# A change to a kernel

A Trainium2 kernel in Tile for eight cores. Each change is traced through the code before it is run; then its result is given, and at the end why.

## The inputs

From the reference program:

~~~python
D_MODEL = 1024
BATCH = 1
SEQ = 512
DEPTH = 2
N_MIXERS = 2
PLE_DIM = 256
ATT_HEADS = 16
ATT_HEAD_DIM = 64
ATT_WIDTH = ATT_HEADS * ATT_HEAD_DIM
QUERY_BLOCK = 128
REC_HEADS = 8
REC_KEY_DIM = 128
REC_VAL_DIM = 128
REC_WIDTH = REC_HEADS * REC_KEY_DIM
REC_VWIDTH = REC_HEADS * REC_VAL_DIM
CHUNK = 64
N_ATT_LAYERS = (DEPTH + 1) // 2
N_REC_LAYERS = DEPTH // 2
EPS = 1e-6
DEPTH_2 = 1
HEAD_DIM = 64
N_HEADS_A = 8
N_HEADS_B = 8
WIDTH_A = N_HEADS_A * HEAD_DIM
WIDTH_B = N_HEADS_B * HEAD_DIM
ROPE_DIM = HEAD_DIM // 4
ROPE_THETA = 500000.0
IDX_HEADS = 8
IDX_DIM = 64
TOPK_MAX = 256
BLOCK_Q = 128
D_FF = 4 * D_MODEL
IN_SPLITS = (WIDTH_A, WIDTH_A, WIDTH_A,
             WIDTH_B, WIDTH_B, WIDTH_B,
             IDX_HEADS * IDX_DIM, IDX_DIM,
             IDX_HEADS,
             D_MODEL, D_MODEL)
IN_COLS = sum(IN_SPLITS)
_drawn_inputs = setup_float32
def setup_float32(seed=0):
    out = dict(first_inputs(seed))
    for name, value in second_inputs(seed + 1).items():
        if name != "x":
            out[name + "_2"] = value
    return out
def setup_float32(seed=0):
    import zlib
    import numpy as np
    out = dict(_drawn_inputs(seed))
    spreads = {}
    factors = {'b_ada_2': 4.807, 'g_post_mix_2': 3.677, 'g_pre_ffn_2': 3.712, 'g_post_ffn_2': 3.82}
    for name, (base, spread) in spreads.items():
        noise = np.random.default_rng([zlib.crc32(name.encode()), seed]).standard_normal(out[name].shape)
        drawn = base * np.exp(spread * noise) if base else spread * noise
        out[name] = __import__('jax').numpy.asarray(drawn.astype(out[name].dtype))
    for name, factor in factors.items():
        out[name] = (out[name] * factor).astype(out[name].dtype)
    return out
def setup_inputs():
    return {k: jnp.asarray(v).astype(jnp.bfloat16) for k, v in setup_float32(0).items()}
~~~

## The kernel

This version passes the check below. Parts that the changes do not touch are left out, as marked.

~~~python
import math
import numpy as np
import ml_dtypes
import concourse.bass as bass
from concourse import mybir
BF = mybir.dt.bfloat16
F32 = mybir.dt.float32
H16 = mybir.dt.float16
ALU = mybir.AluOpType
ACT = mybir.ActivationFunctionType
AX = mybir.AxisListType
ALL = ("core_a", "core_b", "hbm")
GROUPS = [list(range(8))]
NEG = -30000.0
def input_shard_spec():
    return {
        "p": (None, None, ALL, None),
        "att_b_f": (None, ALL),
        "rec_lb": (None, ALL),
        "w_ada_2": (None, None, ALL),
        "b_ada_2": (None, ALL),
        "w_ff1_2": (None, None, ALL),
        "w_ff2_2": (None, ALL, None),
    }
def host_consts():
    p = np.arange(128)[:, None]
    f = np.arange(128)[None, :]
    blocks = {}
    blocks["ident"] = (p == f) * 1.0
    blocks["diagneg"] = np.where(f > p, NEG, 0.0)
    blocks["trineg"] = np.where(p >= f, -1.0, 0.0)
    blocks["negones"] = np.full((128, 128), -1.0)
    blocks["strict01"] = (p < f) * 1.0
    blocks["diagnegT"] = np.where(p >= f, NEG, 0.0)
    f64 = np.arange(64)[None, :]
    blocks["causT"] = ((p % 64) <= f64) * 1.0
    blocks["j64"] = ((p % 64) == f64) * 1.0
# ... lines 38 to 48 stand in the diff
        off[k] = (o, v.shape[1])
# ... lines 50 to 56 stand in the diff
    cos, sin = np.cos(ang), np.sin(ang)
    ropen = np.concatenate([cos, sin], 1).astype(np.float32)
    ropet = np.concatenate([np.concatenate([cos.T, cos.T], 0), np.concatenate([-sin.T, sin.T], 0)], 1).astype(np.float32)
    q = np.arange(512)[:, None]
    k = np.arange(512)[None, :]
    caus = np.where(k > q, -1e30, 0.0).astype(ml_dtypes.bfloat16)
    return off, c16, c32, ropen, ropet, caus
E40 = math.exp(40.0)
E80 = math.exp(80.0)
ROUNDS = 7
def topk_consts():
    up = (np.arange(128) >= 64).astype(np.float64)
    sgn = np.stack([np.ones(128), -np.ones(128)], 1)
    tgt = np.stack([np.full(128, 127.5), np.full(128, -257.5)], 1)
    offs, step = [], []
    for r in range(ROUNDS):
        s = 5.0 ** -(r + 1)
        offs += [(1 + up) * s, -(3 + up) * s]
        step.append(np.full(128, s))
    sstep = [m * s for s in step for m in (1, -1)]
    return None, np.concatenate([sgn, tgt, np.stack(offs + step + sstep, 1)], 1).astype(np.float32)
def kernel(tc, ins, outs):
    from contextlib import ExitStack
    with ExitStack() as st:
        k = Kern(tc.nc, tc, ins, outs, st)
        with tc.manual_schedule():
            k.build()
class Coll:
    def __init__(self, tc, shared, sems):
        self.ctx = tc.collective(replica_groups=GROUPS, shared_outs=shared, sems=sems)
        self.cc = self.ctx.__enter__()
        self.i = 0
    def send(self, dst, src, repeat=None, rearrange=None, acquire=None):
        sem = self.cc.sems[self.i]
        self.i += 1
        kw = {"repeat": repeat} if repeat else {"rearrange": rearrange}
        inc = self.cc.remote_dma_broadcast_einops(dst, src, remote_sem=sem, **kw)
        return (sem, inc, [dst if acquire is None else acquire])
    def close(self, waits):
        for sem, inc, acq in waits:
            self.cc.wait_inc(sem, inc, acquire=acq)
        self.ctx.__exit__(None, None, None)
class Kern:
    def __init__(self, nc, tc, ins, outs, st):
        self.nc, self.tc, self.ins, self.outs = nc, tc, ins, outs
# ... lines 102 to 113 left out
    def bank(self, b, shape=(128, 512), dt=F32):
        return self.ps.tile(list(shape), dt, name=self.nm(f"b{b}"), tag=f"b{b}")
    def tmp(self, shape, dt, tag, bufs=None):
        return self.tp.tile(list(shape), dt, name=self.nm(tag), tag=tag, bufs=bufs)
    def act_t(self, shape, dt, name, tag=None):
        return self.ap.tile(list(shape), dt, name=self.nm(name), tag=tag or name)
    def const(self, shape, dt, name):
        return self.cp.tile(list(shape), dt, name=name)
    def stt(self, out, in0, scalar, in1, op0, op1, **kw):
        return self.nc.vector.scalar_tensor_tensor(out, in0, scalar, in1, op0, op1, **kw)
    def dep(self, a, b, why):
        self.tc.add_manual_dep(a.ins, b.ins.name, mybir.DependencyInfo(mybir.DependencyClass.Sync, mybir.DependencyReason.DATA), reason=why)
    def ld(self, out, in_, eng=None, **kw):
        d = (eng or self.nc.sync).dma_start(out=out, in_=in_, **kw)
        nb = 1
        for x in out.shape:
            nb *= x
        nb *= 4 if out.dtype == F32 else 2
        tot = nb
        for old, b in reversed(self.hist):
            tot += b
            if tot > 1300000:
                self.dep(d, old, "load window")
                break
        if self.gate_ins is not None:
            self.dep(d, self.gate_ins, "load gate")
            self.gate_ins = None
        self.hist.append((d, nb))
        return d
    def gate(self, inst):
        self.gate_ins = inst
    def bc_rows(self, src_row, name, tag=None):
        t = self.cp.tile([128, 512], BF, name=self.nm(name), tag=tag or name)
        for h in range(2):
            self.ld(t[h * 64:(h + 1) * 64, :], src_row[h * 512:(h + 1) * 512].partition_broadcast(64))
        return t
    def load_full(self, src, name, tag):
        t = self.wp.tile([128, 8, 1024], BF, name=self.nm(name), tag=tag)
        v = src.rearrange("(k p) c -> p k c", p=128)
        for s in range(4):
            self.ld(t[:, 2 * s:2 * s + 2, :], v[:, 2 * s:2 * s + 2, :])
        return t
    def warm(self, n, bank=7):
        t = self.bank(bank)
        for _ in range(n):
            self.nc.tensor.matmul(t[:], lhsT=self.C["ident"], rhs=self.t16[:, 0:512], start=True, stop=True)
    def rstd_of(self, cols, bank, extra=None):
        nc = self.nc
        pm = self.bank(bank, (128, 1))
        for i, c in enumerate(cols):
            nc.tensor.matmul(pm[:], lhsT=self.jf, rhs=c, start=(i == 0), stop=(i == len(cols) - 1))
        m = self.tmp([128, 1], F32, "msq")
        nc.vector.tensor_scalar(m[:], pm[:], 1e-6, None, ALU.add)
# ... lines 167 to 169 left out
    def sumsq(self, src, ss):
        junk = self.tmp([128, 512], BF, "junk", bufs=1)
        return self.nc.scalar.activation(junk[:, 0:src.shape[-1]], src, ACT.Square, accum_out=ss)
    def pairs(self, out, lhsT_of, rhs_of, ks, first=True, last=True):
        ks = list(ks)
        for n, k in enumerate(ks):
            for h in range(2):
                self.nc.tensor.matmul(out[h * 64:(h + 1) * 64, :], lhsT=lhsT_of(k), rhs=rhs_of(k, h), start=(first and n == 0), stop=(last and n == len(ks) - 1))
    def proj_T(self, U, w_of, out, m=128, ks=range(8)):
        for k in ks:
            self.nc.tensor.matmul(out[0:m, :], lhsT=w_of(k), rhs=U[:, k, :], start=(k == 0), stop=(k == 7))
    def proj_N(self, U, w_of, out, js=range(4)):
        for j in js:
            for k in range(8):
                self.nc.tensor.matmul(out[:, j, :], lhsT=U[:, k, j * 128:(j + 1) * 128], rhs=w_of(k), start=(k == 0), stop=(k == 7))
    def open_ag(self, name):
        U = self.act_t([128, 8, 512], H16, name, tag=name[:2])
        v = U[:].rearrange("p k (r t) -> p k r t", r=8)
        return U, v
    def norm_T_dg(self, u16, r, banks, name):
        nc = self.nc
        dg = self.tmp([128, 128], H16, "dg")
        nc.vector.tensor_scalar(dg[:], self.C["ident"], r[:], None, ALU.mult)
        uT = self.act_t([128, 8, 64], H16, name, tag="uT")
        for h in range(2):
            pt = self.bank(banks[h], (128, 4, 64))
            for j in range(4):
                nc.tensor.matmul(pt[:, j], lhsT=u16[:, j * 128:(j + 1) * 128], rhs=dg[:, h * 64:(h + 1) * 64], start=True, stop=True)
            if h == 0:
                nc.vector.tensor_copy(uT[:, 0:4, :], pt[:])
            else:
                e = nc.scalar.copy(uT[:, 4:8, :], pt[:])
        return uT, e
    def start(self):
        nc, ins, cp = self.nc, self.ins, self.cp
        off, c16, c32, ropen, ropet, caus = host_consts()
        d16 = nc.inline_tensor(c16, name="c16tab")
        d32 = nc.inline_tensor(c32, name="c32tab")
        tc32, tk32 = topk_consts()
        dk = nc.inline_tensor(tk32, name="tktab")
        self.dram_tabs = (nc.inline_tensor(ropen, name="ropen"), nc.inline_tensor(ropet.astype(np.float16), name="ropet"), nc.inline_tensor(caus, name="caus"), dk)
        self.xf = self.wp.tile([128, 4, 1024], BF, name="xf", tag="wC")
        xv = ins["x"][0].rearrange("(a p) c -> p a c", p=128)
        self.t16 = self.const([128, c16.shape[1]], H16, "t16")
        self.ld(self.xf[:, 0], xv[:, 0])
        nc.scalar.dma_start(out=self.t16[:, 0:128], in_=d16[:, 0:128])
        nc.scalar.preload_act_table_set("natural_log_exp_and_others")
        for a in range(1, 4):
            self.ld(self.xf[:, a], xv[:, a])
        self.C = {k: self.t16[:, o:o + w] for k, (o, w) in off.items()}
        gT0 = self.const([128, 8], BF, "gT0")
        self.ld(gT0[:], ins["norm_pre"][0].rearrange("(k p) -> p k", p=128), allow_slow_non_contiguous=True)
        self.gT0b = gT0
        self.pid = nc.sync.partition_id()
        self.mhalf = self.const([128, 1], F32, "mhalf")
        nc.gpsimd.memset(self.mhalf[:], -0.5)
# ... lines 226 to 242 stand in the diff
        ssa = self.tmp([128, 4], F32, "ssa", bufs=1)
        ssd = self.tmp([128, 4], F32, "ssd", bufs=1)
        ms = self.tmp([128, 4], F32, "ms0", bufs=1)
        r = self.tmp([128, 4], F32, "r0", bufs=1)
# ... lines 247 to 289 stand in the diff
        for j in js:
            self.ld(self.w0[:, j], wa[:, :, bass.ds(self.pid * 128 + j * 1024, 128)])
    def softmax_front(self, S, n, last=None):
        nc = self.nc
        nm = self.tmp([128, 1], F32, "nmax", bufs=4)
        nc.vector.tensor_reduce(nm[:], S[:, 0:n], AX.X, ALU.max, negate=True)
        P = self.tmp([128, 512], H16, "P", bufs=3)
        den = self.tmp([128, 1], F32, "den", bufs=4)
        nc.scalar.activation(P[:, 0:n], S[:, 0:n], ACT.Exp, bias=nm[:], accum_out=den[:])
        return P, den
    def softmax_mid(self, P, den, nb, bank):
        nc = self.nc
        rden = self.tmp([128, 1], F32, "rden", bufs=4)
        nc.vector.reciprocal(rden[:], den[:])
        dg = self.tmp([128, 128], H16, "dg")
        nc.vector.tensor_scalar(dg[:], self.C["ident"], rden[:], None, ALU.mult)
        pt = self.bank(bank, (128, 4, 128))
        for kb in range(nb):
            nc.tensor.matmul(pt[:, kb, :], lhsT=P[:, kb * 128:(kb + 1) * 128], rhs=dg[:], start=True, stop=True)
        return pt
    def softmax_evac(self, pt, nb, on_act=True):
        PT = self.tmp([128, 4, 128], H16, "PT", bufs=3)
        if on_act:
            self.nc.scalar.copy(PT[:, 0:nb, :], pt[:, 0:nb, :])
# ... lines 314 to 316 left out
    def plain_T(self, src16, bank, name, tag):
        nc = self.nc
        pt = self.bank(bank, (128, 4, 2, 64), H16)
        for j in range(4):
            nc.tensor.transpose(pt[:, j], src16[:, j * 128:(j + 1) * 128], self.C["ident"])
        hT = self.act_t([128, 8, 64], H16, name, tag=tag)
        nc.vector.tensor_copy(hT[:, 0:4, :], pt[:, :, 0, :])
        nc.scalar.copy(hT[:, 4:8, :], pt[:, :, 1, :])
        return hT
    def ple_load(self, l):
        pn = self.tmp([64, 256], BF, "pn", bufs=1)
        self.ld(pn[:], self.ins["p"][l, 0, :, :])
        w = self.wp.tile([128, 2, 1024], BF, name=self.nm("wproj"), tag="wproj")
        self.ld(w[:], self.ins["ple_w_proj"][l].rearrange("(k p) c -> p k c", p=128))
        return pn, w
    def ple_pre(self, pn, w, b1, b2):
# ... lines 333 to 336 left out
        for k in range(2):
            nc.tensor.transpose(pt[:, k, :], ph[:, k * 128:(k + 1) * 128], self.C["ident"][0:64, 0:64])
# ... lines 339 to 343 left out
        nc.scalar.mul(pp[:], ps[:], 0.5)
        return pp
    def post(self, yT, wo, wg, gpost, pp, h, hTp, gpre, name, mid=None, mid2=None):
# ... lines 347 to 350 left out
        py = self.bank(1)
        self.pairs(py, lambda k: yT[:, k, :], lambda k, hh: wo[:, k, hh * 512:(hh + 1) * 512], range(8))
        t16 = self.tmp([128, 512], H16, "t16", bufs=1)
        hT = self.act_t([128, 2, 4, 64], H16, "tT", tag="hT")
        pg = self.bank(4)
        pts = []
        hgate(0)
        hgate(1)
        for e in range(2):
            sl = slice(e * 256, e * 256 + 256)
            nc.vector.tensor_tensor(t16[:, sl], py[:, sl], gpost[:, sl], ALU.mult)
            pt = self.bank(2 + e, (128, 2, 2, 64), H16)
            for j in range(2):
                nc.tensor.transpose(pt[:, j], t16[:, (2 * e + j) * 128:(2 * e + j + 1) * 128], self.C["ident"])
            pts.append(pt)
            hgate(2 + e)
        nc.vector.tensor_copy(hT[:, :, 0:2, :], pts[0][:].rearrange("p j h t -> p h j t"))
        ss = self.tmp([128, 1], F32, "ss")
        self.sumsq(py[:], ss[:])
        nc.scalar.copy(hT[:, :, 2:4, :], pts[1][:].rearrange("p j h t -> p h j t"))
        hTf = hT[:].rearrange("p h j t -> p (h j) t")
        gm = lambda ks, **kw: self.pairs(pg, lambda k: hTf[:, k, :], lambda k, hh: wg[:, k, hh * 512:(hh + 1) * 512], ks, **kw)
# ... lines 373 to 376 left out
        nc.scalar.copy(hg[:], ph[:])
# ... lines 378 to 380 left out
        self.stt(yn[:], py[:], r[:], gpost[:], ALU.mult, ALU.mult)
        h1 = self.tmp([128, 512], F32, "h1", bufs=1)
        nc.gpsimd.tensor_tensor(h1[:], yn[:], h[:], ALU.add)
# ... lines 384 to 387 left out
        u16 = self.tmp([128, 512], H16, "u16", bufs=1)
        sss = []
        S = [slice(0, 256), slice(256, 512)]
        for e in range(2):
            self.stt(pre[:, S[e]], pg[:, S[e]], r[:], hg[:, S[e]], ALU.mult, ALU.add)
            nc.scalar.activation(th[:, S[e]], pre[:, S[e]], ACT.Tanh, scale=0.5)
        for e in range(2):
            self.stt(t2[:, S[e]], th[:, S[e]], 1.0, pp[:, S[e]], ALU.add, ALU.mult)
        for e in range(2):
            nc.vector.tensor_tensor(h2[:, S[e]], h1[:, S[e]], t2[:, S[e]], ALU.add)
            s = self.tmp([128, 1], F32, "ss2", bufs=4)
            self.sumsq(h2[:, S[e]], s[:])
            sss.append(s[:])
        for e in range(2):
            if gpre is not None:
                nc.vector.tensor_tensor(u16[:, S[e]], h2[:, S[e]], gpre[:, S[e]], ALU.mult)
            else:
                nc.vector.tensor_copy(u16[:, S[e]], h2[:, S[e]])
        r2 = self.rstd_of(sss, 5)
        if mid2:
            mid2()
        return h2, u16, r2
# ... lines 410 to 437 stand in the diff
            i, hd = units[t]
            n = (i + 1) * 128
# ... lines 440 to 446 stand in the diff
        vN = self.act_t([128, 4, 128], H16, "vN")
        gs = self.act_t([128, 512], F32, "gs")
        po = [None, None]
        for t in range(11):
            if t < 8:
                fr[t] = self.softmax_front(Ss[t], (units[t][0] + 1) * 128)
            if 0 <= t - 1 < 8:
                pt[t - 1] = self.softmax_mid(*fr[t - 1], units[t - 1][0] + 1, (7, 0)[t % 2])
            if t == 2:
                nc.vector.tensor_copy(vN[:], pv[:])
            if 3 <= t + 3 < 8 and t + 3 > 2:
                emit_S(t + 3)
            if 0 <= t - 2 < 8:
                PT[t - 2] = self.softmax_evac(pt[t - 2], units[t - 2][0] + 1, on_act=(t % 2 == 1))
            if t < 4:
                self.proj_T(U, lambda k: w[:, 3, k, :], pg, ks=[2 * t, 2 * t + 1])
            if t == 4:
                th = self.tmp([128, 512], F32, "th", bufs=2)
                nc.scalar.activation(th[:], pg[:], ACT.Tanh, scale=0.5)
                self.stt(gs[:], th[:], 1.0, pg[:], ALU.add, ALU.mult)
            if t >= 3:
# ... lines 468 to 476 stand in the diff
        return po, gs
    def hgrn(self, U):
        nc, C = self.nc, self.C
        w = self.w1
        pf, pq, pg, pi = self.bank(0), self.bank(1), self.bank(2), self.bank(3, (128, 4, 128))
        lo, hi = range(4), range(4, 8)
        wj = lambda j: (lambda k: w[:, j, k, :])
        self.proj_T(U, wj(1), pf, ks=lo)
        self.proj_T(U, wj(0), pq, ks=lo)
        self.proj_T(U, wj(1), pf, ks=hi)
        self.proj_T(U, wj(0), pq, ks=hi)
        self.proj_N(U, wj(2), pi)
        self.proj_T(U, wj(3), pg)
        H = [slice(0, 256), slice(256, 512)]
        ef = self.tmp([128, 512], F32, "g0", bufs=1)
        l1 = self.tmp([128, 512], F32, "g1", bufs=1)
        l2 = self.tmp([128, 512], F32, "g2", bufs=1)
        B = self.tmp([128, 8, 64], F32, "g3", bufs=1)
        Bf = B[:].rearrange("p a b -> p (a b)")
        sg = self.tmp([128, 512], F32, "th", bufs=2)
        kk = self.tmp([128, 512], F32, "t2", bufs=1)
# ... lines 498 to 505 left out
        A, V = nc.scalar, nc.vector
        for e in range(2):
            A.activation(ef[:, H[e]], pf[:, H[e]], ACT.Exp, scale=-1.0)
            V.tensor_scalar(ef[:, H[e]], ef[:, H[e]], E40, None, ALU.min)
        for e in range(2):
            A.activation(l1[:, H[e]], ef[:, H[e]], ACT.Ln, scale=self.lb1[:], bias=1.0)
            A.activation(l2[:, H[e]], ef[:, H[e]], ACT.Ln, bias=1.0)
        dr = self.tmp([128, 7], F32, "dr", bufs=1)
        D = self.tmp([128, 7], F32, "D", bufs=1)
        for e in range(2):
            V.tensor_tensor_scan(Bf[:, H[e]], l1[:, H[e]], l2[:, H[e]], 0.0 if e == 0 else Bf[:, 255:256], ALU.add, ALU.subtract)
            a = slice(4 * e, 4 * e + 4)
            V.tensor_tensor(d[:, a], B[:, a], B[:, a, 31:32].broadcast_to([128, 4, 64]), ALU.subtract)
            A.activation(sg[:, H[e]], l2[:, H[e]], ACT.Exp, scale=-1.0)
            nc.gpsimd.tensor_scalar(kk[:, H[e]], sg[:, H[e]], self.nlb[:], self.plb[:], ALU.mult, ALU.add)
        for e in range(2):
            A.activation(em[:, H[e]], df[:, H[e]], ACT.Exp, scale=-1.0)
            A.activation(ep[:, H[e]], df[:, H[e]], ACT.Exp)
        V.tensor_tensor(dr[:], B[:, 1:8, 31], B[:, 0:7, 31], ALU.subtract)
        A.activation(D[:], dr[:], ACT.Exp)
        A.copy(iN[:], pi[:])
        eg = self.tmp([128, 512], F32, "g0", bufs=1)
        A.activation(eg[:], pg[:], ACT.Exp, scale=-1.0)
        psc, pts = [None, None], [None, None]
        gs = self.act_t([128, 512], F32, "gs")
# ... lines 531 to 536 left out
        def kd_t(e):
            self.stt(kd[:, H[e]], em[:, H[e]], E80, kk[:, H[e]], ALU.min, ALU.mult)
            pts[e] = self.bank((4, 7)[e], (128, 2, 128), BF)
            for j in range(2):
                nc.tensor.transpose(pts[e][:, j, :], kd[:, (2 * e + j) * 128:(2 * e + j + 1) * 128], self.identb[:])
        def qd_s(e):
            self.stt(qd[:, H[e]], ep[:, H[e]], E80, pq[:, H[e]], ALU.min, ALU.mult)
# ... lines 544 to 547 left out
        def zz(cs):
            for c in cs:
                b = (c % 2) * 64
                nc.tensor.matmul(pz[c % 2][:, c // 2, :], lhsT=kN[b:b + 64, c // 2, :], rhs=iN[b:b + 64, c // 2, :], start=True, stop=True)
        def state(c):
# ... lines 553 to 556 left out
            else:
                self.stt(t[:], T[c - 1], D[:, c - 1:c], z, ALU.mult, ALU.add)
            T[c] = t[:]
            A.mul(Sb[:, c, :], T[c], D[:, c:c + 1])
        kd_t(0)
        qd_s(0)
        V.tensor_copy(kN[:, 0:2, :], pts[0][:])
        zz(range(4))
        kd_t(1)
        A.copy(kN[:, 2:4, :], pts[1][:])
# ... lines 567 to 570 left out
        def mask(e, q):
            b = q * 64
            V.tensor_tensor(sT[b:b + 64, 2 * e:2 * e + 2, q, :], psc[e][b:b + 64, :, q, :], C["causT"][b:b + 64].unsqueeze(1).broadcast_to([64, 2, 64]), ALU.mult)
# ... lines 574 to 579 left out
        for c in range(7):
            if c:
                state(c)
            if c == 1:
                A.activation(eg[:], eg[:], ACT.Ln, bias=1.0)
            if c == 3:
                A.activation(eg[:], eg[:], ACT.Exp, scale=-1.0)
# ... lines 587 to 590 left out
            if c == 5:
                A.activation(o2[:, H[0]], pos[0][:].rearrange("p a b -> p (a b)"), ACT.Square)
            if c == 6:
                pm[0] = self.bank(5, (128, 256))
                nc.tensor.matmul(pm[0][:], lhsT=C["ones128"], rhs=o2[:, H[0]], start=True, stop=True)
        self.stt(gs[:], eg[:], self.outg[:], pg[:], ALU.mult, ALU.mult)
# ... lines 597 to 601 left out
        A.activation(rs[0][:], pm[0][:], ACT.Ln, bias=self.eps[:])
        V.tensor_tensor(og[:, H[0]], gs[:, H[0]], pos[0][:].rearrange("p a b -> p (a b)"), ALU.mult)
        A.activation(o2[:, H[1]], pos[1][:].rearrange("p a b -> p (a b)"), ACT.Square)
        pm[1] = self.bank(6, (128, 256))
        nc.tensor.matmul(pm[1][:], lhsT=C["ones128"], rhs=o2[:, H[1]], start=True, stop=True)
        self.warm(7, 2)
        A.activation(rs[0][:], rs[0][:], ACT.Exp, scale=-0.5)
        V.tensor_tensor(og[:, H[1]], gs[:, H[1]], pos[1][:].rearrange("p a b -> p (a b)"), ALU.mult)
        A.activation(rs[1][:], pm[1][:], ACT.Ln, bias=self.eps[:])
        A.activation(rs[1][:], rs[1][:], ACT.Exp, scale=-0.5)
# ... lines 612 to 614 left out
    def ada_load(self):
        nc, ins = self.nc, self.ins
        w = self.wada = self.wp.tile([128, 8, 768], BF, name="wada", tag="wD")
        v = ins["w_ada_2"][0].rearrange("(k p) c -> p k c", p=128)
        for s in range(4):
            self.ld(w[:, s * 2:(s + 1) * 2, :], v[:, s * 2:(s + 1) * 2, :])
    def ada_small(self):
        ins = self.ins
# ... lines 623 to 686 left out
    def norm_mod_T(self, u16, r, G, sh, banks, name, pos=range(8)):
        nc = self.nc
        dg = self.tmp([128, 128], H16, "dg")
        nc.vector.tensor_scalar(dg[:], self.C["ident"], r[:], None, ALU.mult)
        uT = self.act_t([128, 8, 64], H16, name, tag="uT")
        pts = [self.bank(b, (128, 2, 2, 64)) for b in banks]
# ... lines 693 to 700 left out
    def rope(self, eng, src, out, n, m, tag):
# ... lines 702 to 708 left out
        eng.tensor_tensor(tt[1][:], x2, sinb, ALU.mult)
        eng.tensor_tensor(tt[2][:], x2, cosb, ALU.mult)
        eng.tensor_tensor(tt[3][:], x1, sinb, ALU.mult)
        eng.tensor_tensor(out[:, :, 0:8], tt[0][:], tt[1][:], ALU.subtract)
        eng.tensor_tensor(out[:, :, 8:16], tt[2][:], tt[3][:], ALU.add)
    def indexer(self, uT, c, wqk):
        nc, C = self.nc, self.C
        A, V, P = nc.scalar, nc.vector, nc.tensor
        w = self.w2i
        pk, pw = self.bank(1, (64, 64)), self.bank(3, (128, 4))
        pq = [self.bank(2, (64, 4, 64)), self.bank(5, (64, 4, 64))]
        KO = (0, 1, 4, 5, 2, 3, 6, 7)
        for n, k in enumerate(KO):
            P.matmul(pk[:], lhsT=uT[:, k, :], rhs=w[:, k, 512:576], start=(n == 0), stop=(n == 7))
        def pqm(e, ks):
            for k in ks:
                P.matmul(pq[e][:].rearrange("p h d -> p (h d)"), lhsT=uT[:, k, :], rhs=w[:, k, e * 256:e * 256 + 256], start=(k == 0), stop=(k == 7))
# ... lines 726 to 729 left out
        V.tensor_copy(kf[:, 0, :], pk[:, 0:16])
        V.tensor_copy(kq[:, 0, :], pk[:])
        self.rope(V, kf, kq, 64, 1, "ka")
        ptk = self.bank(0, (64, 64), H16)
        P.transpose(ptk[:], kq[:, 0, :], C["ident"][0:64, 0:64])
# ... lines 735 to 739 left out
        qk = self.act_t([64, 8, 64], H16, "qk")
# ... lines 741 to 743 left out
        def pam(ks):
            self.pairs(pA, lambda k: uT[:, k, :], lambda k, hh: wqk[:, k, hh * 512:(hh + 1) * 512], ks, first=(ks[0] == 0), last=(ks[-1] == 7))
        qkT = self.act_t([64, 8, 64], H16, "qkT")
        H = [slice(0, 4), slice(4, 8)]
        V.tensor_copy(qfs[0][:], pq[0][:, :, 0:16])
        A.copy(qk[:, H[0]], pq[0][:])
        ev = A.copy(kTo[:], ptk[:])
        wk = c.send(self.kiT[:], kTo[:], repeat="R p f -> S p R f")
        self.ada_bc_out(1)
        self.rope(V, qfs[0], qk[:, H[0]], 64, 4, "rp")
        V.tensor_copy(qfs[1][:], pq[1][:, :, 0:16])
        A.copy(qk[:, H[1]], pq[1][:])
        pam([0])
        for e in range(2):
            pt = self.bank((1, 2)[e], (64, 4, 64), H16)
            for j in range(4):
                P.transpose(pt[:, j, :], qk[:, 4 * e + j, :], C["ident"][0:64, 0:64])
            A.copy(qkT[:, H[e]], pt[:])
            if e == 0:
                pam([1, 2])
            if e == 0:
                self.rope(V, qfs[1], qk[:, H[1]], 64, 4, "rp")
# ... lines 766 to 768 left out
        for m in range(4):
            V.tensor_scalar(wd[:, m], C["j64"].unsqueeze(1).broadcast_to([128, 2, 64]), wi[:, m:m + 1], None, ALU.mult)
        akq = self.act_t([128, 8, 64], H16, "akq", tag="kT")
# ... lines 772 to 775 left out
        def evac():
            A.copy(akq[:], pav)
            A.copy(qfA[:], pav[:, :, 0:16])
            self.rope(nc.gpsimd, qfA, akq, 128, 8, "rA")
        self.akq_rest, self.akq_evac = rest, evac
        return qkT, wd, wk, ev, akq
    def scores(self, qkT, wd, bproj):
# ... lines 783 to 801 left out
        nc.scalar.copy(isc[:], pis[:])
# ... lines 803 to 807 left out
        nc.vector.tensor_tensor(rng[:], mx[:], mn[:], ALU.subtract)
# ... lines 809 to 811 left out
    def select(self, isc, lo, tab, bg, bank):
        nc = self.nc
        V = nc.vector
        sgn, tgt = self.tk[:, 0:2], self.tk[:, 2:4]
        j1 = self.tmp([128, 512], BF, "junk", bufs=1)
# ... lines 817 to 819 left out
        self.stt(thr[:], sgn, lo[:], tab[:, 0:2], ALU.mult, ALU.add)
        pj = None
        for r in range(ROUNDS):
            if r:
                nlo = self.tmp([128, 1], F32, "lo", bufs=2)
                thr = self.tmp([128, 2], F32, "thr", bufs=2)
                self.stt(thr[:], tab[:, 3 * ROUNDS + 2 * r - 2:3 * ROUNDS + 2 * r], pj[:], base[:], ALU.mult, ALU.add)
                self.stt(nlo[:], pj[:], tab[:, 2 * ROUNDS + r - 1:2 * ROUNDS + r], lo[:], ALU.mult, ALU.add)
                lo = nlo
            cnt = self.tmp([128, 2], F32, "cnt", bufs=2)
            nc.scalar.activation(j2[:], isc[:], ACT.Sign, bias=thr[:, 1:2], accum_out=cnt[:, 1:2])
            V.tensor_scalar(j1[:], isc[:], thr[:, 0:1], 0.0, ALU.is_ge, ALU.add, accum_out=cnt[:, 0:1])
            fl = self.tmp([128, 2], BF, "fl", bufs=2)
            V.tensor_tensor(fl[:], cnt[:], tgt, ALU.is_ge)
            pj = self.bank(bank, (128, 1))
            for e in range(2):
                nc.tensor.matmul(pj[:], lhsT=self.j01, rhs=fl[:, e:e + 1], start=(e == 0), stop=(e == 1))
            if r + 1 < ROUNDS:
                base = self.tmp([128, 2], F32, "tkbase", bufs=2)
                self.stt(base[:], sgn, lo[:], tab[:, 2 * r + 2:2 * r + 4], ALU.mult, ALU.add)
            bg(r)
        nlo = self.tmp([128, 1], F32, "lo", bufs=2)
        self.stt(nlo[:], pj[:], tab[:, 3 * ROUNDS - 1:3 * ROUNDS], lo[:], ALU.mult, ALU.add)
        mask = self.act_t([128, 512], H16, "mask")
        V.tensor_scalar(mask[:], isc[:], nlo[:], NEG, ALU.is_lt, ALU.mult)
        return mask
    def build(self):
        nc, tc, ins = self.nc, self.tc, self.ins
        cp, wp = self.cp, self.wp
        self.start()
        C = self.C
        G = nc.gpsimd
# ... lines 852 to 858 stand in the diff
        self.kiT = self.const([64, 8, 64], H16, "kiT")
        self.qaT = self.const([128, 4, 2, 64], H16, "qaT")
        self.xs = self.const([128, 512], BF, "xs")
        for h in range(2):
            self.ld(self.xs[h * 64:(h + 1) * 64, :], ins["x"][0, bass.ds(pid * 64, 64), h * 512:(h + 1) * 512])
# ... lines 864 to 888 stand in the diff
        po, gs = self.fox(U0)
        y = self.act_t([128, 512], H16, "y", tag="y")
        for e in (1, 0):
            ev = self.stt(y[:, e * 256:(e + 1) * 256], po[e][:], 0.5, gs[:, e * 256:(e + 1) * 256], ALU.mult, ALU.mult)
        c.close([c.send(yT[:], y[:].rearrange("p (s f) -> p s f", s=8), rearrange="R p S f -> S p R f")])
        self.warm(2)
        hT0 = self.plain_T(x16, 1, "hT0", "hT0")
        self.warm(3)
        pp0 = self.ple_pre(pn0, wpr0, 5, 0)
        self.gate(ev)
        self.w1 = wp.tile([128, 4, 8, 128], BF, name="w1", tag="w1")
        wr = ins["rec_w_in"][0].rearrange("(k p) c -> p k c", p=128)
        gpre1 = self.bc_rows(ins["norm_pre"][1], "gpre", tag="gpre")
        for j in (1, 0, 2, 3):
            self.ld(self.w1[:, j], wr[:, :, bass.ds(pid * 128 + j * 1024, 128)])
        w2 = ins["w_in_2"][0].rearrange("(k p) c -> p k c", p=128)
        self.w2i = wp.tile([128, 8, 584], BF, name="w2i", tag="w0")
        for s in range(2):
            self.ld(self.w2i[:, 4 * s:4 * s + 4, :], w2[:, 4 * s:4 * s + 4, 3072:3656])
        self.ada_act()
        U1, U1v = self.open_ag("U1")
        c = Coll(tc, [U1v], 2)
# ... lines 911 to 913 left out
        h, u16, r = self.post(yT, wo0, wg0, gpost0, pp0, self.xs, hT0, gpre1, "hS1", mid0, lambda: self.warm(2, 7))
        nc.scalar.preload_act_table_set("natural_log_exp_and_others")
        uT, ev = self.norm_T_dg(u16, r, (0, 6), "uT1")
        c.close([c.send(U1v[:, 0:4], uT[:, 0:4], repeat="R p k t -> S p k R t"), c.send(U1v[:, 4:8], uT[:, 4:8], repeat="R p k t -> S p k R t")])
        self.gate(ev)
        pn1, wpr1 = self.ple_load(1)
        gpost1 = self.bc_rows(ins["norm_post"][1], "gpost", tag="gpost")
        wo1 = self.load_full(ins["rec_w_out"][0], "wo1", "wA")
        wg1 = self.load_full(ins["ple_w_gate"][1], "wg1", "wB")
        h16 = self.tmp([128, 512], H16, "t16", bufs=1)
        nc.vector.tensor_copy(h16[:], h[:])
        mine = self.modmine
        nc.vector.tensor_tensor(mine[:, 0:6], self.modm[:], self.bT[:], ALU.add)
        hT1 = self.plain_T(h16, 4, "hT1", "hT0")
        self.warm(4)
        allm = self.const([128, 8, 8], F32, "modall")
        c = Coll(tc, [allm[:]], 1)
        c.close([c.send(allm[:], mine[:], repeat="R p f -> S p R f")])
        yT = self.act_t([128, 8, 64], H16, "yT", tag="yTb")
        c = Coll(tc, [yT[:]], 1)
        y, ev = self.hgrn(U1)
        c.close([c.send(yT[:], y[:].rearrange("p (s f) -> p s f", s=8), rearrange="R p S f -> S p R f")])
# ... lines 936 to 938 left out
        self.rope_n = self.const([128, 16], F32, "ropen_t")
        self.caus = self.const([128, 512], BF, "caus_t")
        for e in range(2):
            self.ld(self.rope_n[e * 64:(e + 1) * 64, :], self.dram_tabs[0][bass.ds(pid * 64, 64), :])
            self.ld(self.caus[e * 64:(e + 1) * 64, :], self.dram_tabs[2][bass.ds(pid * 64, 64), :])
        self.tk = self.const([128, 4 + 5 * ROUNDS], F32, "tk")
        self.ld(self.tk[:], self.dram_tabs[3][:, :])
        wqk = wp.tile([128, 8, 1024], BF, name="w2qk", tag="wD")
        for s in range(4):
            self.ld(wqk[:, 2 * s:2 * s + 2, :], w2[:, 2 * s:2 * s + 2, 0:1024])
        w2h = self.w2h = self.act_t([128, 8, 4, 64], BF, "w2h", tag="U1")
        for n, o in enumerate((2048, 1536, 1024, 2560)):
            self.ld(w2h[:, :, n], w2[:, :, bass.ds(pid * 64 + o, 64)])
        self.ada_finish(allm)
        self.j01_t = self.const([128, 128], BF, "j01")
        nc.vector.tensor_scalar(self.j01_t[:], self.jf, 1024.0, None, ALU.mult)
        self.j01 = self.j01_t[:]
        U2, U2v = self.open_ag("U0")
        c = Coll(tc, [U2v, self.kiT[:]], 2)
# ... lines 958 to 960 left out
        h, u16, r = self.post(yT, wo1, wg1, gpost1, pp1, h, hT1, None, "hS2", mid1, lambda: self.warm(5, 4))
        uT, ev = self.norm_mod_T(u16, r, self.G1, self.sh1, (0, 6), "uT2")
        nc.scalar.preload_act_table_set("natural_log_exp_and_others")
        w_a = c.send(U2v, uT[:], repeat="R p k t -> S p k R t")
# ... lines 965 to 969 left out
        for s in range(4):
            self.ld(wgA[:, 2 * s:2 * s + 2, :], w2[:, 2 * s:2 * s + 2, 3656:4680])
        wgB = wp.tile([128, 8, 1024], BF, name="wgB", tag="wD")
        for s in range(4):
            self.ld(wgB[:, 2 * s:2 * s + 2, :], w2[:, 2 * s:2 * s + 2, 4680:5704])
        wup = wp.tile([128, 8, 1024], BF, name="wup", tag="wB")
        for b, nme in enumerate(("w_up_a_2", "w_up_b_2")):
            for s in range(2):
                self.ld(wup[b * 64:(b + 1) * 64, s * 4:s * 4 + 4, :], ins[nme][0].rearrange("(k p) c -> p k c", p=64)[:, s * 4:s * 4 + 4, :])
        wo2 = self.load_full(ins["w_out_2"][0], "wo2", "wA")
        kTall = wp.tile([128, 4, 512], H16, name="kTall", tag="wproj2")
        vall = wp.tile([128, 8, 4, 64], H16, name="vall", tag="wproj")
        ckv = Coll(tc, [kTall[:], vall[:]], 2)
# ... lines 983 to 990 left out
        for s in range(4):
            self.ld(ff1[:, 2 * s:2 * s + 2, :], ins["w_ff1_2"][0].rearrange("(k p) c -> p k c", p=128)[:, 2 * s:2 * s + 2, :])
        ff2 = wp.tile([128, 4, 1024], BF, name="ff2", tag="w1")
        for s in range(4):
            self.ld(ff2[:, s:s + 1, :], ins["w_ff2_2"][0].rearrange("(k p) c -> p k c", p=128)[:, s:s + 1, :])
        U3, U3v = self.open_ag("U1")
        c = Coll(tc, [U3v], 2)
# ... lines 998 to 1000 left out
        c.close([c.send(U3v[:, 4 * e:4 * e + 4], uT[:, 4 * e:4 * e + 4], repeat="R p k t -> S p k R t") for e in range(2)])
        self.warm(9)
        recv = [wp.tile([128, 8, (384, 128)[e]], BF, name=f"recv{e}", tag=("wD", "wproj2")[e]) for e in range(2)]
        c = Coll(tc, [recv[0][:], recv[1][:]], 2)
        self.ffn(U3, ff1, ff2, recv, c, x2)
    def background(self, U, uT, wgA, wgB, akq, ckv, kTall, vall):
        nc, C, W, tc = self.nc, self.C, self.w2h, self.tc
        st = self.s2 = {}
        A, V, P, G = nc.scalar, nc.vector, nc.tensor, nc.gpsimd
        kB, qB = self.qz[0][0:64], self.qz[1][0:64]
# ... lines 1011 to 1015 left out
        yTB = st["yTB"] = self.act_t([128, 8, 64], H16, "yTB", tag="yTa")
# ... lines 1017 to 1022 left out
        def bproj(ks):
            if ks[0] == 0:
                st["pB"] = self.bank(5)
            for k in ks:
                P.matmul(st["pB"][:], lhsT=W[:, k, 0:2, :].rearrange("p a b -> p (a b)"), rhs=U[:, k, :], start=(k == 0), stop=(k == 7))
        def at():
            pt = st["pT"] = self.bank(6, (128, 4, 128), H16)
            for u in range(4):
                P.transpose(pt[:, u, :], akq[:, 2 * u:2 * u + 2, :].rearrange("p a b -> p (a b)"), C["ident"])
# ... lines 1032 to 1055 left out
        def S(us):
# ... lines 1057 to 1116 left out
        st.update(thA=thA, vN=vN, y=y, nn=nn, bproj=bproj, sp0b=sp0b, Aw=Aw, gB=lambda a: gate_mm("gBpsum", 4, wgB, a))
        return [r0, r1, r2, r3, r4, r5, r6]
    def sel_attn(self, mask, vall, kTall, yTA):
        nc, C, st = self.nc, self.C, self.s2
        A, V, P = nc.scalar, nc.vector, nc.tensor
# ... lines 1122 to 1143 left out
        po = self.bank(3)
        poa = po[0:64, :].rearrange("p (h t) -> p h t", h=8)
        def pv(u):
# ... lines 1147 to 1176 left out
    def post2(self, yTA, yTB, wup, wo2, h, thA, thB):
        nc = self.nc
        pa, pb = self.bank(0), self.bank(1)
        for p0, po, yy in ((0, pa, yTA), (64, pb, yTB)):
# ... lines 1181 to 1186 left out
        for e in range(2):
            sl = slice(e * 256, e * 256 + 256)
# ... lines 1189 to 1196 left out
        py = self.bank(4)
# ... lines 1198 to 1207 left out
        for e in range(2):
            sl = slice(e * 256, e * 256 + 256)
# ... lines 1210 to 1213 left out
        for e in range(2):
            sl = slice(e * 256, e * 256 + 256)
            nc.scalar.copy(u16[:, sl], x2[:, sl])
        return u16, x2, self.rstd_of(sss, 5)
    def ffn(self, U, ff1, ff2, recv, c, x2):
# ... lines 1219 to 1236 left out
        W = (384, 128)
# ... lines 1238 to 1240 left out
        for e in range(2):
            g, c0 = (1, 4)[e], (0, 384)[e]
            for r8 in range(0, 8, g):
                pf = self.bank((4, 5, 6, 7)[step % 4], (128, g, W[e]))
# ... lines 1245 to 1259 left out
        for e in range(2):
            sl = slice((0, 384)[e], (384, 512)[e])
# ... lines 1262 to 1273 left out
        for e in range(2):
            sl = slice(e * 256, e * 256 + 256)
# ... lines 1276 to 1282 left out
~~~

## The check

Each version is built for the chip and then run in the instruction-level simulator with its race detector on. The run must end, and the outputs must be finite and agree with the reference within bounds. A version can fail by a data race, a semaphore race, a deadlock, NaN or inf, wrong values, a read of memory that it has not written, or a refusal by the build. The simulator fills memory that was never written with NaN and refuses most reads of bytes that still belong to an earlier tile. Tile gives a tile its slot at its first write; tiles of one tag take their slots in the order in which the code first writes them, while other ready work may be reordered; a deadlock over slots is found when the kernel is built.

## Change 1, to the kernel above

~~~diff
--- before.py
+++ after.py
@@ -38,11 +38,7 @@
     f16_ = np.arange(16)[None, :]
     blocks["rm"] = np.where((p < 16) & (p == (f16_ + 8) % 16), 1.0, 0.0)
     blocks["ones128"] = np.full((128, 128), 1.0 / 128)
-    sel = np.zeros((128, 256))
-    sel[0, 0:128] = -1.0
-    sel[32, 0:128] = -1.0
-    sel[1, 128:256] = -1.0
-    sel[33, 128:256] = -1.0
+    sel = np.where((p % 32 < 4) & (p % 2 == np.arange(256)[None, :] // 128), -1.0, 0.0)
     blocks["negsel"] = sel
     off, cols, o = {}, [], 0
     for k, v in blocks.items():
@@ -50,7 +46,7 @@
         cols.append(v)
         o += v.shape[1]
     c16 = np.concatenate(cols, 1).astype(np.float16)
-    c32 = np.concatenate([(p == f) * 1.0, ((p % 64) == (f % 64)) / 1024.0], 1).astype(np.float32)
+    c32 = np.concatenate([(p == f) * 1.0, ((p % 64) == (f % 64)) / 1024.0, np.where((p % 32 == 2) | (p % 32 == 3), -1.0, 0.0)], 1).astype(np.float32)
     pos = np.arange(512, dtype=np.float32)
     inv = (500000.0 ** (-np.arange(0, 16, 2, dtype=np.float32) / 16)).astype(np.float32)
     ang = pos[:, None] * inv[None, :]
@@ -226,17 +222,18 @@
         self.load_fox_f()
         self.load_fox_w([0, 1])
         self.ld(self.t16[:, 128:], d16[:, 128:])
-        t32 = self.const([128, 256], F32, "t32")
+        t32 = self.const([128, 257], F32, "t32")
         self.ld(t32[:], d32[:, :])
         self.jf = t32[:, 128:256]
+        self.lomask = t32[:, 256:257]
         self.load_fox_w([2, 3])
     def load_fox_f(self):
         wa = self.ins["att_w_in"][0].rearrange("(k p) c -> p k c", p=128)
         self.w0 = self.wp.tile([128, 4, 8, 128], BF, name="w0", tag="w0")
         self.w0f = self.wp.tile([128, 8, 2], BF, name="w0f")
         self.ld(self.w0f[:], wa[:, :, bass.ds(self.pid * 2 + 4096, 2)], allow_slow_non_contiguous=True)
-        self.bft = self.const([2, 1], BF, "bft")
-        self.ld(self.bft[:], self.ins["att_b_f"].rearrange("a b -> b a"), allow_slow_non_contiguous=True)
+        self.bft = self.const([1, 2], BF, "bft")
+        self.ld(self.bft[:], self.ins["att_b_f"][0:1, :])
     def norm0(self):
         nc = self.nc
         U = self.act_t([128, 8, 512], H16, "U0", tag="U0")
@@ -247,43 +244,49 @@
         junk = self.tmp([128, 512], BF, "junk", bufs=1)
         jd = self.tmp([128, 512], BF, "junk2", bufs=1)
         x = self.xf
-        pts = [self.bank(b) for b in range(7)]
+        pts = [self.bank(b, (128, 2, 256)) for b in range(7)]
         w = self.bank(7)
         for _ in range(5):
             nc.tensor.matmul(w[:], lhsT=x[:, 0, 0:128], rhs=x[:, 0, 0:512], start=True, stop=True)
-        pts.append(self.bank(7))
+        pts.append(self.bank(7, (128, 2, 256)))
         def dg_mm(a):
             dg = self.tmp([128, 128], H16, "dg")
             nc.vector.tensor_scalar(dg[:], self.C["ident"], r[:, a:a + 1], None, ALU.mult)
+            o = (a % 2) * 128
             for k in range(8):
-                nc.tensor.matmul(pts[k][:, a * 128:(a + 1) * 128], lhsT=x[:, a, k * 128:(k + 1) * 128], rhs=dg[:], start=True, stop=True)
+                nc.tensor.matmul(pts[(a // 2) * 4 + k // 2][:, k % 2, o:o + 128], lhsT=x[:, a, k * 128:(k + 1) * 128], rhs=dg[:], start=True, stop=True)
         def sq(a):
-            nc.scalar.activation(junk[:], x[:, a, 0:512], ACT.Square, accum_out=ssa[:, a:a + 1])
-            self.stt(jd[:], x[:, a, 512:1024], 1.0, x[:, a, 512:1024], ALU.mult, ALU.mult, accum_out=ssd[:, a:a + 1])
+            nc.scalar.activation(junk[:], x[:, a, 0:512], ACT.Square, scale=1.0 / 32, accum_out=ssa[:, a:a + 1])
+            self.stt(jd[:], x[:, a, 512:1024], 1.0 / 1024, x[:, a, 512:1024], ALU.mult, ALU.mult, accum_out=ssd[:, a:a + 1])
         def rst(a):
             c = slice(a, a + 1)
-            nc.vector.tensor_tensor(ms[:, c], ssa[:, c], ssd[:, c], ALU.add)
-            nc.vector.tensor_scalar(ms[:, c], ms[:, c], 1.0 / 1024, 1e-6, ALU.mult, ALU.add)
+            nc.vector.tensor_scalar(ms[:, c], ssa[:, c], ssd[:, c], 1e-6, ALU.add, ALU.add)
             nc.gpsimd.tensor_tensor(r[:, c], ms[:, c], self.mhalf[:], ALU.pow)
+        def evac(h, bs):
+            for b in bs:
+                for k in (2 * b, 2 * b + 1):
+                    o, i = U[:, k, h * 256:(h + 1) * 256], pts[h * 4 + b][:, k % 2, :]
+                    if b % 2:
+                        nc.scalar.mul(o, i, self.gT0[:, k:k + 1])
+                    else:
+                        nc.vector.tensor_scalar(o, i, self.gT0[:, k:k + 1], None, ALU.mult)
         sq(0)
+        rst(0)
         sq(1)
-        rst(0)
+        dg_mm(0)
+        rst(1)
         sq(2)
-        rst(1)
-        dg_mm(0)
+        dg_mm(1)
+        rst(2)
+        self.gT0 = self.const([128, 8], F32, "gT0f")
+        nc.gpsimd.tensor_copy(self.gT0[:], self.gT0b[:])
         sq(3)
-        rst(2)
-        dg_mm(1)
         rst(3)
         dg_mm(2)
-        self.gT0 = self.const([128, 8], F32, "gT0f")
-        nc.gpsimd.tensor_copy(self.gT0[:], self.gT0b[:])
+        evac(0, [0, 1])
         dg_mm(3)
-        for k in range(8):
-            if k % 2:
-                nc.scalar.mul(U[:, k, :], pts[k][:], self.gT0[:, k:k + 1])
-            else:
-                nc.vector.tensor_scalar(U[:, k, :], pts[k][:], self.gT0[:, k:k + 1], None, ALU.mult)
+        evac(0, [2, 3])
+        evac(1, range(4))
         return U
     def load_fox_w(self, js):
         wa = self.ins["att_w_in"][0].rearrange("(k p) c -> p k c", p=128)
@@ -410,28 +413,54 @@
     def fox(self, U):
         nc, C = self.nc, self.C
         w = self.w0
-        pf, pq, pk, pv, pg = self.bank(0), self.bank(1), self.bank(2), self.bank(4, (128, 4, 128)), self.bank(3)
-        self.proj_T(U, lambda k: self.w0f[:, k, :], pf, 2)
-        self.proj_T(U, lambda k: w[:, 0, k, :], pq)
-        self.proj_T(U, lambda k: w[:, 1, k, :], pk)
-        a = self.tmp([2, 512], F32, "g0", bufs=1)
-        m = self.tmp([2, 512], F32, "g1", bufs=1)
-        nc.scalar.activation(a[:], pf[0:2, :], ACT.Abs, bias=self.bf_t[:])
-        nc.vector.tensor_scalar(m[:], pf[0:2, :], self.bf_t[:], 0.0, ALU.add, ALU.min)
+        qk = [self.bank(b, (128, 2, 256)) for b in range(2)]
+        pf, pv, pg = self.bank(2, (128, 128)), self.bank(4, (128, 4, 128)), self.bank(3)
+        ks = (0, 2, 1, 3, 4, 6, 5, 7)
+        qz = self.qz
+        kT = self.act_t([128, 512], H16, "kT")
+        def proj(h, j):
+            for n, k in enumerate(ks):
+                nc.tensor.matmul(qk[h][:, j, :], lhsT=w[:, j, k, :], rhs=U[:, k, h * 256:(h + 1) * 256], start=(n == 0), stop=(n == 7))
+        def copies(h, eng):
+            sl = slice(h * 256, (h + 1) * 256)
+            for e in range(2):
+                r = slice(e * 64, e * 64 + 64)
+                if eng:
+                    nc.scalar.mul(qz[e][r, sl], qk[h][r, 0, :], 0.125)
+                else:
+                    nc.vector.tensor_scalar(qz[e][r, sl], qk[h][r, 0, :], 0.125, None, ALU.mult)
+            if eng:
+                nc.scalar.copy(kT[:, sl], qk[h][:, 1, :])
+            else:
+                nc.vector.tensor_copy(kT[:, sl], qk[h][:, 1, :])
+        def proj_f(blocks):
+            for b in blocks:
+                o = pf[b * 32:(b + 1) * 32, :]
+                nc.tensor.matmul(o, lhsT=self.bfr[:], rhs=self.ones1[:], start=True, stop=False)
+            for n, k in enumerate(ks):
+                for b in blocks:
+                    nc.tensor.matmul(pf[b * 32:(b + 1) * 32, :], lhsT=self.w0z[:, k, :], rhs=U[:, k, b * 128:(b + 1) * 128], start=False, stop=(n == 7))
+        proj(0, 0)
+        proj(0, 1)
+        proj_f(range(4))
+        proj(1, 0)
+        proj(1, 1)
+        a = self.tmp([128, 128], F32, "g0", bufs=1)
+        m = self.tmp([128, 128], F32, "g1", bufs=1)
+        cs = self.tmp([128, 128], F32, "g2", bufs=1)
+        ch = self.tmp([128, 128], H16, "g3", bufs=1)
+        caug = self.caug
+        copies(0, 0)
+        nc.scalar.activation(a[:], pf[:], ACT.Abs)
+        nc.vector.tensor_scalar(m[:], pf[:], 0.0, None, ALU.min)
         nc.scalar.activation(a[:], a[:], ACT.Exp, scale=-1.0)
         nc.scalar.activation(a[:], a[:], ACT.Ln, bias=1.0)
-        qz = self.qz
-        nc.scalar.mul(qz[0][0:64, :], pq[0:64, :], 0.125)
-        cs = self.tmp([2, 512], F32, "g2", bufs=1)
         nc.vector.tensor_tensor_scan(cs[:], m[:], a[:], 0.0, ALU.add, ALU.subtract)
-        nc.scalar.mul(qz[1][64:128, :], pq[64:128, :], 0.125)
-        kT = self.act_t([128, 512], H16, "kT")
-        nc.scalar.copy(kT[:], pk[:])
-        caug = self.caug
-        nc.vector.tensor_copy(caug[0:2, :], cs[:])
-        nc.vector.tensor_tensor(caug[32:34, :], cs[:], caug[0:2, :], ALU.subtract)
+        nc.vector.tensor_copy(ch[:], cs[:])
+        self.stt(caug[:], ch[:], self.lomask, cs[:], ALU.mult, ALU.add)
         nc.scalar.preload_act_table_set("exp_and_others")
-        units = [(i, hd) for i in (3, 2, 1, 0) for hd in range(2)]
+        copies(1, 1)
+        units = [(i, hd) for i in (1, 3, 2, 0) for hd in range(2)]
         Sb = [5, 6, 1, 2]
         Ss, fr, pt, PT = {}, {}, {}, {}
         def emit_S(t):
@@ -440,7 +469,12 @@
             S = Ss[t] = self.bank(Sb[t % 4])
             nc.tensor.matmul(S[:, 0:n], lhsT=qz[hd][:, i * 128:n], rhs=kT[:, 0:n], start=True, stop=False)
             nc.tensor.matmul(S[:, i * 128:n], lhsT=C["ident"], rhs=C["diagneg"], start=False, stop=False)
-            nc.tensor.matmul(S[:, 0:n], lhsT=C["negsel"][:, hd * 128:(hd + 1) * 128], rhs=caug[:, 0:n], start=False, stop=True)
+            for b in range(i + 1):
+                o = S[:, b * 128:(b + 1) * 128]
+                sl = C["negsel"][:, hd * 128:(hd + 1) * 128]
+                if b:
+                    nc.tensor.matmul(o, lhsT=sl[0:32 * b], rhs=caug[0:32 * b, 127:128].broadcast_to([32 * b, 128]), start=False, stop=False)
+                nc.tensor.matmul(o, lhsT=sl[32 * b:32 * b + 32], rhs=caug[32 * b:32 * b + 32, :], start=False, stop=(b == i))
         for t in range(3):
             emit_S(t)
         self.proj_N(U, lambda k: w[:, 2, k, :], pv)
@@ -468,9 +502,9 @@
                 i, hd = units[t - 3]
                 b = hd * 64
                 if t == 3:
-                    po[1] = self.bank(4, (128, 256))
-                if t == 7:
-                    po[0] = self.bank(3, (128, 256))
+                    po[0] = self.bank(4, (128, 256))
+                if t == 5:
+                    po[1] = self.bank(3, (128, 256))
                 o = (i % 2) * 128
                 for kb in range(i + 1):
                     nc.tensor.matmul(po[i // 2][b:b + 64, o:o + 128], lhsT=vN[:, kb, b:b + 64], rhs=PT[t - 3][:, kb, :], start=(kb == 0), stop=(kb == i))
@@ -852,7 +886,7 @@
         pid = self.pid
         self.identb = self.const([128, 128], BF, "identb")
         self.qz = [self.const([128, 512], H16, f"qz{e}") for e in range(2)]
-        self.caug = self.const([128, 512], H16, "caug")
+        self.caug = self.const([128, 128], H16, "caug")
         self.sT = self.const([128, 4, 2, 64], H16, "sT")
         self.eps = self.const([128, 1], F32, "eps")
         self.modmine = self.const([128, 8], F32, "modmine")
@@ -864,25 +898,31 @@
         pn0, wpr0 = self.ple_load(0)
         gpost0 = self.bc_rows(ins["norm_post"][0], "gpost", tag="gpost")
         wg0 = self.load_full(ins["ple_w_gate"][0], "wg0", "wB")
+        wo0 = self.load_full(ins["att_w_out"][0], "wo0", "wA")
         self.ada_small()
         self.lb = self.const([128, 2], BF, "lb")
         self.ld(self.lb[:], ins["rec_lb"].rearrange("a b -> b a"), allow_slow_non_contiguous=True)
         self.og = self.const([128, 1], BF, "og")
         self.ld(self.og[:], ins["rec_out_norm"].rearrange("a b -> b a"), allow_slow_non_contiguous=True)
-        wo0 = self.load_full(ins["att_w_out"][0], "wo0", "wA")
         self.ada_load()
-        U0 = self.norm0()
-        self.bf_t = self.const([2, 1], F32, "bf32")
-        nc.vector.tensor_copy(self.bf_t[:], self.bft[:])
+        self.w0z = self.const([128, 8, 32], BF, "w0z")
+        self.bfr = self.const([1, 32], BF, "bfr")
+        self.ones1 = self.const([1, 128], BF, "ones1")
+        G.memset(self.w0z[:], 0.0)
+        G.memset(self.bfr[:], 0.0)
+        G.memset(self.ones1[:], 1.0)
         G.memset(self.eps[:], 1e-6)
         for t in self.qz:
             G.memset(t[:], 0.0)
-        G.memset(self.caug[:], 0.0)
-        yT = self.act_t([128, 8, 64], H16, "yT", tag="yTa")
-        c = Coll(tc, [yT[:]], 1)
         G.memset(self.sT[:], 0.0)
         G.memset(self.qaT[:], 0.0)
         G.memset(self.modmine[:], 0.0)
+        U0 = self.norm0()
+        for o in (0, 2):
+            G.tensor_copy(self.w0z[:, :, o:o + 2], self.w0f[:])
+            G.tensor_copy(self.bfr[:, o:o + 2], self.bft[:])
+        yT = self.act_t([128, 8, 64], H16, "yT", tag="yTa")
+        c = Coll(tc, [yT[:]], 1)
         x16 = self.tmp([128, 512], H16, "u16", bufs=1)
         nc.gpsimd.tensor_copy(x16[:], self.xs[:])
         nc.gpsimd.tensor_copy(self.identb[:], C["ident"])
~~~

### Trace

1. Inventory.
- `negsel` becomes -1 at rows p%32 < 4 whose parity matches the head. `c32` gains column 256 (-1 at p%32 in {2,3}), kept as `lomask`; `t32` is 257 wide.
- `bft` becomes [1,2].
- `norm0`: eight banks of (128,2,256), new scale factors, halves evacuated by `evac`.
- `fox`: `qk` in b0/b1, `pf` (128,128) in b2, `pv` b4, `pg` b3; new `proj`, `copies`, `proj_f`; tags g0 to g3; new `units`; blockwise negsel matmuls in `emit_S`; `po[0]` in b4 at t=3, `po[1]` in b3 at t=5.
- `build`: `caug` [128,128], new `w0z`, `bfr`, `ones1`, memsets moved ahead of `norm0`, `wo0` loaded earlier.

2. Constants. Are the decay rows selected correctly? `w0z` columns 0:2 and 2:4 both hold the two heads' weights, so within a 32-row block, rows 0 and 2 are head 0 and rows 1 and 3 are head 1. For hd=0 the mask keeps rows with p%2==0, namely 0 and 2; for hd=1 it keeps 1 and 3. `stt(caug, ch, lomask, cs, mult, add)` gives fp16(cs) in rows 0,1 and cs-ch in rows 2,3. High plus low, negated: correct. Rows 4 to 31 see zero weights and zero bias, so `cs` there is about -0.69 per column, finite, and meets a zero weight.

3. `norm0` arithmetic. ACT squares x/32, giving x²/1024; DVE multiplies x/1024 by x. `rst` adds `ssa`, the [128,1] fp32 pointer `ssd` and 1e-6: the same mean plus epsilon. A pointer and an immediate in one DVE instruction are legal.
dg_mm(0): k=0 writes pts[0][:,0,0:128], k=7 writes pts[3][:,1,0:128]. dg_mm(1) fills o=128. dg_mm(2) and (3) fill pts[4..7]. `evac(0,[0,1])` reads pts 0 and 1, k 0 to 3, all complete after a=1. `evac(1, range(4))` reads pts 4 to 7 after a=3. Every U[:,k,half] is written once. Each group is a single matmul, so `start=True` clearing bits loses no data. `pts[7]` takes b7 after the warm tile `w`, whose writes come earlier in the code. `gT0` is copied before the first `evac`.

4. New operands' writers. `w0z`, `bfr`, `ones1` are memset in full by GpSimd before `norm0`, then columns 0:4 are copied from `w0f` and `bft`. `w0f` and `bft` are loaded in `load_fox_f`, called inside `start`. `att_b_f` is sharded on its second axis, so `[0:1, :]` holds the core's two biases. `qz` zero halves are written before `copies`. GpSimd touches only SBUF here. This closes.

5. `proj_f`. For b=0..3 a K=1 matmul writes pf[32b:32b+32] with start, then eight K=128 matmuls accumulate. Could one block's start clear another's bits? The zero region is bank × quadrant, as the Trainium skill's PSUM page states, and each block is exactly one quadrant. These are different column tiles, and the K=1 row tile is contained in the K=128 one. Start partitions 0, 32, 64, 96 are legal. Closed.

6. Halves and PSUM slots. Unit 0 is (1,0): it reads qz columns 128:256 and kT 0:256, half 0, from `copies(0,0)`. Unit 2 is (3,0), using half 1 from `copies(1,1)`, emitted earlier. S(0) takes b5, S(1) b6, S(2) b1 after `qk[1]` is copied, S(3) b2 after `pf` is read. `softmax_mid` at t=1 takes b0, after `copies(0,0)`. `pv` in b4 is read at t=2 and `po[0]` takes b4 at t=3. `pg` is last read at t=4 and `po[1]` takes b3 at t=5. Units i=3,2 go to po[1], i=1,0 to po[0]; unit 7 lands at t=10. No slot cycle appears.

7. Does `emit_S` compute the right sum? For i=3, block b=2 adds `sl[0:64]` times column 127 of blocks 0 and 1, then `sl[64:96]` times `caug[64:96]`: total of earlier blocks plus the local scan. Block 0 has only the local term. Accumulation: the first matmul starts over 0:n, the rest have start=False, so they add. Only block i gets stop=True; the skill's PSUM page says last_mm has no observable effect. Values are right when nothing collides.

8. Where do those matmuls run in the array? Quoted: `lhsT=sl[32 * b:32 * b + 32], rhs=caug[32 * b:32 * b + 32, :]`. For unit 0, i=1, S in b5:
- b=0: rows 0:32, output S[:,0:128].
- b=1: `sl[0:32]`, rows 0:32, output S[:,128:256].
- b=1: `sl[32:64]`, rows 32:64, output S[:,128:256].
For unit 2, i=3, the sequence goes on with rows 0:64, 64:96, 0:96, 96:128, all into the one bank. The outputs span 128 partitions, hence all four quadrants.

9. Can two of them be in flight together? Rows 0:32 and 32:64 are disjoint row groups, and the TensorE page says matmuls in different row groups run concurrently, starting about 4 ns apart. Before the change the negsel product was one matmul with K=128, spanning every row group. The skill's PSUM page states that different row tiles may not access one PSUM bank at the same time, that software must synchronise them, and that such writes raise PSUM_COLLISION from 4 fp32 columns up; these matmuls have 128.

10. Does anything order the pair? No other instruction stands between the two b=1 matmuls of unit 0, and no semaphore is requested. Tile gives two TensorE instructions queue order only, and its documentation excepts exactly two row tiles writing one bank. Program-order completion does not help, because the hazard is simultaneous access. Elsewhere the kernel separates them: `zz` with rows b=0 and b=64 uses `pz[c % 2]`, two tiles, and `post2` pairs row bases 0 and 64 with `pa` and `pb`. Here all row tiles share `S`. The suspicion stays open and becomes the finding.

11. Remaining places. `wo0` uses tag wA, while `xf` uses wC, so its earlier load waits on nothing new in the printed lines. Tags g0 to g3 hold smaller tiles than `hgrn` puts there. The ACT mul and copy after the table preload are in every set. `pf` is read by ACT and DVE, which Tile serialises per bank.

12. Forecast. The arithmetic, slots and writers close. The one fault is the PSUM bank conflict between row tiles 0:32 and 32:64 in `emit_S`, present from the first unit. It depends on the checker modelling row-tile concurrency, so some doubt remains; a bank conflict reported as a race is the likeliest end.

Verdict before the run: it fails with a data race (chance of passing: 36 in 100).

### Result

The version failed with a data race.

~~~text
concourse.bass_interp.WorkerRaceCondition: Worker process crashed during simulation: 1 (exit code 1), 2 (exit code 1), 3 (exit code 1), 4 (exit code 1), 5 (exit code 1), 6 (exit code 1), 7 (exit code 1), 8 (exit code 1)
Worker 1 raised bass_rust.PsumBankConflict: PSUM bank conflict (core 0): PE WRITE(b5_38_394) and the earlier PE WRITE(b5_38_394) both use PSUM bank 5, partitions 0-31, and nothing orders them: the earlier instruction is PE instruction #218 and engine PE is only synchronized with PE instructions through #178. PSUM collision: two Tensor Engine matmuls from different row tiles (stationary operands at SBUF partitions 0 and 32, tiling mode 32x128) write the same PSUM bank quadrant (partitions 0-127 and 0-127) without ordering. The PE array runs different row tiles of one tiling mode concurrently; o [cut]
Prior Instruction I-398 :  PE Matmult out=[dt.float32@b5_38_394_set+128:[[512, 128], [1, 128]]] in=[dt.float16@caug_140_set+127:[[128, 32], [0, 128]], dt.float16@t16_112_set+1040:[[1296, 32], [1, 128]]] start_tensor_calc=False stop_tensor_calc=False tile_size=(32, 128) tile_position=(0, 0) ldweights=False  layer=timed_kernel
Current Instruction I-399 :  PE Matmult out=[dt.float32@b5_38_394_set+128:[[512, 128], [1, 128]]] in=[dt.float16@caug_140_set+4096:[[128, 32], [1, 128]], dt.float16@t16_112_set+42512:[[1296, 32], [1, 128]]] start_tensor_calc=False stop_tensor_calc=True tile_size=(32, 128) tile_position=(32, 0) ldweights=False  update:S[PE_88]+=5 layer=timed_kernel
Prior Instruction Traceback:
File "kernel.py", line 79, in kernel
k.build()
File "kernel.py", line 929, in build
po, gs = self.fox(U0)
File "kernel.py", line 479, in fox
emit_S(t)
File "kernel.py", line 476, in emit_S
~~~

## Trying a fix

Step 9 found it, with steps 8 and 10: I-398 has stationary rows 0 to 31, I-399 rows 32 to 63, and both write bank 5 at `S` offset 128. Message is cut. The decay sum needs one full-height product again, fed by block scans already expanded with earlier blocks' totals.

~~~diff
--- before.py
+++ after.py
@@ -458,5 +458,10 @@
         nc.vector.tensor_tensor_scan(cs[:], m[:], a[:], 0.0, ALU.add, ALU.subtract)
         nc.vector.tensor_copy(ch[:], cs[:])
-        self.stt(caug[:], ch[:], self.lomask, cs[:], ALU.mult, ALU.add)
+        for b in range(4):
+            r = slice(b * 32, b * 32 + 32)
+            e = (b + 1) * 128
+            self.stt(caug[r, b * 128:e], ch[r, :], self.lomask[r, :], cs[r, :], ALU.mult, ALU.add)
+            if b < 3:
+                nc.vector.tensor_copy(caug[r, e:512], caug[r, e - 1:e].broadcast_to([32, 512 - e]))
         nc.scalar.preload_act_table_set("exp_and_others")
         copies(1, 1)
@@ -470,10 +475,5 @@
             nc.tensor.matmul(S[:, 0:n], lhsT=qz[hd][:, i * 128:n], rhs=kT[:, 0:n], start=True, stop=False)
             nc.tensor.matmul(S[:, i * 128:n], lhsT=C["ident"], rhs=C["diagneg"], start=False, stop=False)
-            for b in range(i + 1):
-                o = S[:, b * 128:(b + 1) * 128]
-                sl = C["negsel"][:, hd * 128:(hd + 1) * 128]
-                if b:
-                    nc.tensor.matmul(o, lhsT=sl[0:32 * b], rhs=caug[0:32 * b, 127:128].broadcast_to([32 * b, 128]), start=False, stop=False)
-                nc.tensor.matmul(o, lhsT=sl[32 * b:32 * b + 32], rhs=caug[32 * b:32 * b + 32, :], start=False, stop=(b == i))
+            nc.tensor.matmul(S[:, 0:n], lhsT=C["negsel"][:, hd * 128:(hd + 1) * 128], rhs=caug[:, 0:n], start=False, stop=True)
         for t in range(3):
             emit_S(t)
@@ -887,5 +887,5 @@
         self.identb = self.const([128, 128], BF, "identb")
         self.qz = [self.const([128, 512], H16, f"qz{e}") for e in range(2)]
-        self.caug = self.const([128, 128], H16, "caug")
+        self.caug = self.const([128, 512], H16, "caug")
         self.sT = self.const([128, 4, 2, 64], H16, "sT")
         self.eps = self.const([128, 1], F32, "eps")
@@ -918,4 +918,5 @@
         G.memset(self.qaT[:], 0.0)
         G.memset(self.modmine[:], 0.0)
+        G.memset(self.caug[:], 0.0)
         U0 = self.norm0()
         for o in (0, 2):
~~~

Every product into `S` now spans all 128 rows, so no two row tiles meet there. Column block b reads totals of earlier quadrants, the local scan of quadrant b and zeros below, which is the wanted prefix sum. The four-block scan stays. The new risks are 768 more bytes per partition for `caug`, against a space total that is not printed, and a later fault that the first one hid. Both look small. Chance of passing: 84 in 100.

The patched version passed the check.

The run bears out the cause: with one 128-row product into `S` and the expanded `caug`, the check passes; the patched version was not run on a chip. The patch cures the fault by removing the smaller row tiles from `emit_S`. The four-block scan stays. It gives up the compact [128, 128] `caug` and the per-block products, and adds three more `stt` writes of `caug` and three broadcast copies on the Vector engine, plus a memset.

## Why change 1 failed

The deciding rule is in the message and the Trainium skill's PSUM page: different row tiles of one tiling mode must not write one bank quadrant unordered. Tile gives two TensorE instructions queue order only. Before the change, the negsel product had K=128, so it met no other row tile in the bank.

The chip has this hazard too: the PSUM page reports error 1004, measured for such writes at four or more fp32 columns, and here there are 128. That was not run for this kernel.

The trace in hindsight. The forecast was right, by the real cause. Steps 8 to 10 decided it, and they hold on the row ranges, the shared bank and the missing order. Step 12's doubt, "depends on the checker modelling row-tile concurrency", is settled: the checker does model it. Step 10's `zz` and `post2` comparisons and step 11's tag remark rest partly on lines left out. The closings on `norm0`, `proj_f`, the writers and the slots fit the patched version, which passed with `norm0` and `proj_f` left as they were.

To carry over. When a full-height matmul is split into products over partition sub-ranges that accumulate in one PSUM bank, list the stationary start partitions: two different row tiles of one tiling mode writing one bank quadrant with only queue order between them can collide.
